# A change to a kernel

A Trainium2 kernel in raw Bass. Each change is traced through the code before it is run; then its result is given, and at the end why.

## The inputs

From the reference program:

~~~python
D_MODEL = 1024
BATCH = 1
SEQ = 512
DEPTH = 2
DEC_BATCH = 8
DEC_SEQ = 1
PAST_LEN = 2048
PAGE_SIZE = 128
N_A_LAYERS = DEPTH // 2
N_B_LAYERS = DEPTH - N_A_LAYERS
H_A = 4
DK_A = D_MODEL // 2 // H_A
DV_A = D_MODEL // H_A
QK_A = H_A * DK_A
VW_A = H_A * DV_A
GATE_RANK = 16
GATE_TAU = 16.0
GLA_CHUNK = 32
IN_A = 2 * QK_A + 2 * VW_A + GATE_RANK
H_B = 8
DH_B = D_MODEL // (2 * H_B)
DV_B = 2 * DH_B
KW_B = H_B * 2 * DH_B
VW_B = H_B * DV_B
Q_BLOCK = 128
N_EXPERTS = 16
N_GROUPS = 4
EXPERTS_PER_GROUP = N_EXPERTS // N_GROUPS
TOP_K = 2
D_FF_EXPERT = D_MODEL // 2
DEEPNORM_ALPHA = (2.0 * DEPTH) ** 0.25
DEEPNORM_BETA = (8.0 * DEPTH) ** -0.25
LN_EPS = 1e-5
RMS_EPS = 1e-6
NEG_BIG = -1e30
kernel_name = 'yoco_gla_diffattn_grouped_moe_step'
~~~

The reference program's inputs, by name, type and shape:

~~~text
x_prompt: float32 [1, 512, 1024]
x_sample: float32 [8, 1, 1024]
c_prompt: float32 [1, 1024]
c_sample: float32 [8, 1024]
state_gla: float32 [1, 8, 4, 128, 256]
cache_k: float32 [160, 128, 8, 128]
cache_v: float32 [160, 128, 8, 128]
page_table: int32 [8, 16]
w_ada: float32 [2, 1024, 6144]
b_ada: float32 [2, 6144]
ln_mix_g: float32 [2, 1024]
ln_mix_b: float32 [2, 1024]
ln_ffn_g: float32 [2, 1024]
ln_ffn_b: float32 [2, 1024]
w_in_a: float32 [1, 1024, 3088]
w_gate_up_a: float32 [1, 16, 512]
b_gate_a: float32 [1, 512]
gn_a: float32 [1, 256]
w_o_a: float32 [1, 1024, 1024]
w_ada_kv: float32 [1024, 2048]
b_ada_kv: float32 [2048]
w_kv: float32 [1024, 2048]
w_q_b: float32 [1, 1024, 1024]
lam_q1: float32 [1, 64]
lam_k1: float32 [1, 64]
lam_q2: float32 [1, 64]
lam_k2: float32 [1, 64]
subln_b: float32 [1, 128]
w_o_b: float32 [1, 1024, 1024]
w_router: float32 [1024, 16]
b_router: float32 [16]
w_exp_gate: float32 [2, 16, 1024, 512]
w_exp_up: float32 [2, 16, 1024, 512]
w_exp_down: float32 [2, 16, 512, 1024]
~~~

## The kernel

This version passes the check below. Parts that the changes do not touch are left out, as marked.

~~~python
import math
from contextlib import ExitStack, nullcontext
import numpy as np
import concourse.bass as bass
from concourse import mybir
F32 = mybir.dt.float32
I32 = mybir.dt.int32
ALU = mybir.AluOpType
ACT = mybir.ActivationFunctionType
AX = mybir.AxisListType
P = 128
D = 1024
KT = D // P
SEQ, NS = 512, 8
TOK = SEQ + NS
TILES = [(i, P) for i in range(SEQ // P)] + [(SEQ // P, NS)]
NTT = len(TILES)
PAST, PAGE = 2048, 128
PAGES = PAST // PAGE
HA, DKA, DVA, CH = 4, 128, 256, 32
HB, DHB, DVB = 8, 64, 128
# ... lines 22 to 27 left out
SLOT_TILES = (2 * TOK + NE * (P - 1)) // P
SLOTS = SLOT_TILES * P
MORE = SLOT_TILES - NE
# ... lines 31 to 34 left out
def m_semaphore(nc, name):
    s = nc.alloc_semaphore(name=name)
    held.append(s)
    return nullcontext(s)
# ... lines 39 to 47 left out
def allocate(nc, ctx):
    m = Mem()
    def sb(name, shape, dt=F32):
        return ctx.enter_context(nc.sbuf_tensor(name, shape, dt))
    m.x = sb("x_res", [P, NTT, D])
    m.xt = sb("xt", [P, KT, SEQ + 32])
    m.M = sb("arena_m", [P, 8 * D])
    m.mod = m.M[:, 0:6 * D].rearrange("p (s v n) -> p s v n", v=3, n=D)
    m.lnr = view(m.M, 6 * D, 2, D)
    m.ident = sb("ident", [P, P])
# ... lines 58 to 68 left out
    m.ct = view(m.small, 224, KT, 32)
    m.W = sb("arena_w", [P, 24576])
    m.R = sb("arena_r", [P, 9984])
    m.ps = [ctx.enter_context(nc.psum_tensor(f"ps{i}", [P, 512], F32)) for i in range(8)]
    m.psd = lambda n: m.ps[n]
    m.modD = nc.dram_tensor("mod_rows", (NVEC, NS + 1, D), F32).ap()
    m.xmD = nc.dram_tensor("xm_rows", (TOK, D), F32).ap()
# ... lines 76 to 80 left out
def view(t, off, *shape):
    n = int(np.prod(shape))
    v = t[:, off:off + n]
    if len(shape) == 2:
        return v.rearrange("p (a b) -> p a b", b=shape[1])
    if len(shape) == 3:
        return v.rearrange("p (a b c) -> p a b c", b=shape[1], c=shape[2])
    return v
def wait(eng, sem, value):
    if not isinstance(value, int) or value > 0:
        eng.wait_ge(sem, value)
def first_chunks(nc, ctx, m, name, src):
    m.wr = [view(m.W, u * 4096, KT, 512) for u in range(2)]
    return [(m.wr[c], src.rearrange("(p k) n -> p k n", k=KT)[:, :, c * 512:(c + 1) * 512],
             ctx.enter_context(m_semaphore(nc, f"{name}_w_in{c}"))) for c in range(2)]
def stage_constants(nc, ctx, m):
    s_z = ctx.enter_context(m_semaphore(nc, "const_filled"))
    s_id = ctx.enter_context(m_semaphore(nc, "ident_ok"))
    with nc.Block() as block:
        @block.gpsimd
        def _(g):
            nc.gpsimd.memset(m.ident[:, :], 0.0).then_inc(s_z, 1)
            nc.gpsimd.memset(m.ones[:, :], 1.0)
            nc.gpsimd.memset(m.mv[:, :, :], 1.0)
            nc.gpsimd.memset(m.xt[:, :, TOK:SEQ + 32], 0.0)
            g.wait_ge(s_z, 1)
            nc.gpsimd.affine_select(out=m.ident[:, :], in_=m.ident[:, :], compare_op=ALU.not_equal, fill=1.0,
                                    base=0, pattern=[[-1, P]], channel_multiplier=1).then_inc(s_id, 1)
        @block.vector
        def _(v):
            v.wait_ge(s_id, 1)
            nc.vector.tensor_reduce(out=m.fold[:, :], in_=m.ident[:, :].rearrange("p (g r) -> p r g", r=32), axis=AX.X, op=ALU.add)
def sample_parts(nc, m, bank, lhs, w):
    for k in range(KT):
        g = k % 4
        last = nc.tensor.matmul(bank[32 * g:32 * g + 32, :], lhs[:, k, :], w[:, k, :], start=(k < 4), stop=(k >= 4),
                                tile_position=(0, 32 * g))
# ... lines 118 to 120 left out
class Ada:
    COLS = 4 * 512
    STEPS = KT // 2
    def __init__(self, nc, ctx, m, a, name, groups, bufs, bias, rows, banks):
        sem = lambda n: ctx.enter_context(m_semaphore(nc, f"{name}_ada_{n}"))
        self.nc, self.m, self.groups = nc, m, groups
        self.bufs = [view(b, 0, 2, self.COLS) for b in bufs]
        self.bias, self.rows, self.banks = bias, rows, banks
        self.w_in = [sem(f"w_in{u}") for u in range(len(bufs))]
        self.b_in, self.used, self.mm, self.ev = (sem(n) for n in ("b_in", "used", "mm", "ev"))
        self.stored = [sem(f"stored{u}") for u in range(len(rows))]
# ... lines 132 to 137 left out
    def load(self, sp, s):
        n, q, u = s // self.STEPS, s % self.STEPS, s % len(self.bufs)
        if q == 0:
            wait(sp, self.mm, n)
            sp.dma_start(self.bias, self.src[n][1].unsqueeze(0)).then_inc(self.b_in, 16)
        wait(sp, self.used, s - len(self.bufs) + 1)
        sp.dma_start(self.bufs[u], self.src[n][0][:, 2 * q:2 * q + 2, :]).then_inc(self.w_in[u], 16)
    def product(self, pe, s):
        n, q, u = s // self.STEPS, s % self.STEPS, s % len(self.bufs)
        bank = self.banks[n % len(self.banks)]
        pe.wait_ge(self.w_in[u], 16 * (s // len(self.bufs) + 1))
        if q == 0:
            wait(pe, self.ev, n - len(self.banks) + 1)
            pe.wait_ge(self.b_in, 16 * n + 16)
            for g in range(4):
                self.nc.tensor.matmul(bank[32 * g:32 * g + 32, :], self.m.ones[0:1, 0:32], self.bias[:, 512 * g:512 * g + 512],
                                      start=True, stop=False, tile_position=(0, 32 * g))
        for k in range(2):
            for g in range(4):
                last = self.nc.tensor.matmul(bank[32 * g:32 * g + 32, :], self.m.ct[:, 2 * q + k, :],
                                             self.bufs[u][:, k, 512 * g:512 * g + 512], start=False,
                                             stop=(q == self.STEPS - 1 and k == 1), tile_position=(0, 32 * g))
        last.then_inc(self.used, 1)
        if q == self.STEPS - 1:
            pe.wait_ge(self.used, s + 1)
            pe.nop().then_inc(self.mm, 1)
    def evacuate(self, eng, copy, n):
        u = n % len(self.rows)
        eng.wait_ge(self.mm, n + 1)
        wait(eng, self.stored[u], 64 * (n // len(self.rows)))
        copy(self.rows[u], self.banks[n % len(self.banks)][:, :]).then_inc(self.ev, 1)
    def store(self, eng, n):
        eng.wait_ge(self.ev, n + 1)
        for g in range(4):
            eng.dma_start(self.m.modD[self.groups[n] + g // 2, :, (g % 2) * 512:(g % 2 + 1) * 512],
                          self.rows[n % len(self.rows)][32 * g:32 * g + NS + 1, :]).then_inc(self.stored[n % len(self.rows)], 16)
    def finish(self, eng):
        for u in range(len(self.rows)):
            wait(eng, self.stored[u], 64 * ((len(self.groups) + len(self.rows) - 1 - u) // len(self.rows)))
# ... lines 177 to 194 stand in the diff
        def _(pe):
            pe.wait_ge(c_in, 32)
            for k in range(KT):
                last = nc.tensor.transpose(m.ps[0][:, k * 16:k * 16 + NS + 1],
                                           crow.rearrange("b (p k) -> b k p", k=KT)[:, k, :],
# ... lines 200 to 218 stand in the diff
def stage_modulate(nc, ctx, m, name, vec, nvec, have=0, x_in=None, keep_rows=False, ahead=()):
    sem = lambda n: ctx.enter_context(m_semaphore(nc, f"{name}_{n}"))
    mod_in, gate_in, xm_ok, tr, cp = (sem(n) for n in ("mod_in", "gate_in", "xm_ok", "transposed", "copied"))
    rows_out = [sem(f"rows_out{u}") for u in range(2)]
    xm = [m.R[:, u * D:(u + 1) * D] for u in range(2)]
    with nc.Block() as block:
        @block.sync
        def _(sp):
            if not have:
                modulation_rows(sp, m, vec, 0, 2, mod_in)
            if have < nvec == 3:
                modulation_rows(sp, m, vec, 2, 3, gate_in)
            for buf, src, loaded in ahead:
                sp.dma_start(buf, src).then_inc(loaded, 16)
            if keep_rows:
                for i, r in TILES:
                    sp.wait_ge(xm_ok, i + 1)
                    sp.dma_start(m.xmD[i * P:i * P + r, :], xm[i % 2][0:r, :]).then_inc(rows_out[i % 2], 16)
                for u in range(2):
                    sp.wait_ge(rows_out[u], 16 * ((NTT + 1 - u) // 2))
            if have < nvec == 3:
                sp.wait_ge(gate_in, 32)
        @block.vector
        def _(v):
            if not have:
                v.wait_ge(mod_in, 32)
            if x_in is not None:
                v.wait_ge(x_in, 32)
            for i, r in TILES:
                kind = i // (NTT - 1)
# ... lines 249 to 257 left out
        def _(pe):
            for i, r in TILES:
# ... lines 260 to 262 left out
                for k in range(KT):
                    last = nc.tensor.transpose(m.ps[4 * (i % 2) + k // 4][:, (k % 4) * P:(k % 4) * P + r],
                                               xm[i % 2][0:r, :].rearrange("t (p k) -> t k p", k=KT)[:, k, :],
                                               m.ident[0:r, 0:r])
                last.then_inc(tr, 1)
        @block.scalar
        def _(s):
            for i, r in TILES:
                s.wait_ge(tr, i + 1)
                for n in range(2):
                    last = nc.scalar.copy(m.xt[:, 4 * n:4 * n + 4, i * P:i * P + r],
                                          m.ps[4 * (i % 2) + n][:, :].rearrange("p (k t) -> p k t", t=P)[:, :, 0:r])
                last.then_inc(cp, 1)
def stage_gla_project(nc, ctx, m, a, ahead):
    sem = lambda n: ctx.enter_context(m_semaphore(nc, f"glap_{n}"))
# ... lines 278 to 282 left out
    m.v = view(m.W, 8192, NTT, D)
    m.r = view(m.W, 13312, NTT, D)
    m.q = view(m.W, 18432, HA, TOK)
    m.k = view(m.W, 18432 + HA * TOK, HA, TOK)
    m.g = m.R[:, 0:HA * TOK]
    m.gp, m.gs = view(m.R, 0, SEQ // P, HA, P), view(m.R, HA * SEQ, HA, NS)
    t1 = m.R[:, HA * TOK:2 * HA * TOK]
    wgd = view(m.R, 2 * HA * TOK, KT, 16)
    wgu = m.R[0:16, 2 * HA * TOK + 128:2 * HA * TOK + 640]
    gd = m.R[0:16, 2 * HA * TOK + 640:2 * HA * TOK + 640 + TOK]
    bg = m.small[:, 0:HA]
    w_src = a["w_in_a"][0].rearrange("(p k) n -> p k n", k=KT)
    ada = Ada(nc, ctx, m, a, "glap", [2, 4, 12, 6], [m.M[:, u * 4096:(u + 1) * 4096] for u in range(2)], m.R[0:1, 7680:7680 + Ada.COLS],
              [m.R[:, 6656 + 512 * u:7168 + 512 * u] for u in range(2)], [m.ps[6], m.ps[7], m.ps[2], m.ps[3]])
    with nc.Block() as block:
        @block.sync
        def _(sp):
            ada_next = {2: range(0, 5), 3: range(5, 9), 4: range(9, 13), 5: range(13, 16)}
            for c in range(1, 6):
                if c >= 2:
                    for step in ada_next[c]:
                        ada.load(sp, step)
# ... lines 305 to 315 left out
        def _(pe):
            for c in range(2):
                pe.wait_ge(w_in[c], 16)
                for h in range(HA):
# ... lines 320 to 322 left out
                    for k in range(KT):
                        w = m.wr[c][:, k, h * P:(h + 1) * P]
                        nc.tensor.matmul(m.ps[n % 2][:, :], w, m.xt[:, k, 0:SEQ], start=(k == 0), stop=(k == KT - 1))
                        last = nc.tensor.matmul(m.ps[2 + n % 2][:, 0:NS], w, m.xt[:, k, SEQ:TOK],
                                                start=(k == 0), stop=(k == KT - 1))
                    last.then_inc(qk_mm, 1)
                    ada.product(pe, n)
            pe.wait_ge(g_in, 48)
            pe.wait_ge(qk_ev, 2 * HA)
            for k in range(KT):
                nc.tensor.matmul(m.ps[0][0:16, :], wgd[:, k, :], m.xt[:, k, 0:SEQ], start=(k == 0), stop=(k == KT - 1))
                last = nc.tensor.matmul(m.ps[1][0:16, 0:NS], wgd[:, k, :], m.xt[:, k, SEQ:TOK],
# ... lines 335 to 337 left out
            for h in range(HA):
                if h >= 1:
                    pe.wait_ge(z_ev, h)
                nc.tensor.matmul(m.ps[2][:, :], wgu[:, h * P:(h + 1) * P], gd[:, 0:SEQ], start=True, stop=True)
                nc.tensor.matmul(m.ps[3][:, 0:NS], wgu[:, h * P:(h + 1) * P], gd[:, SEQ:TOK],
                                 start=True, stop=True).then_inc(z_mm, 1)
            for c in range(4):
                pe.wait_ge(w_in[c % 2], 16 * (c // 2 + 2))
                wait(pe, sh_cp, c)
                sample_parts(nc, m, m.ps[0], m.xt[:, :, SEQ:SEQ + 32], m.wr[c % 2]).then_inc(sh_mm, 1)
                for i in range(NTT - 1):
                    n = c * (NTT - 1) + i
                    wait(pe, *((v_ev, n - 3) if n - 4 < 2 * (NTT - 1) else (r_ev, n - 3 - 2 * (NTT - 1))))
                    if n == 2:
                        pe.wait_ge(ada.ev, 2)
                        pe.wait_ge(z_ev, HA)
                    for k in range(KT):
                        last = nc.tensor.matmul(m.ps[4 + n % 4][:, :], m.xt[:, k, i * P:(i + 1) * P],
                                                m.wr[c % 2][:, k, :], start=(k == 0), stop=(k == KT - 1))
                    last.then_inc(vr_mm, 1)
                    if n >= 2 and n < 10:
                        ada.product(pe, 2 * HA + n - 2)
# ... lines 360 to 363 left out
        def _(s):
            for n in range(2 * HA):
                s.wait_ge(qk_mm, n + 1)
                dst = (m.q, m.k)[n // HA]
                scale = DKA ** -0.5 if n < HA else 1.0
                nc.scalar.activation(dst[:, n % HA, 0:SEQ], m.ps[n % 2][:, :], ACT.Copy, scale=scale)
                nc.scalar.activation(dst[:, n % HA, SEQ:TOK], m.ps[2 + n % 2][:, 0:NS], ACT.Copy,
                                     scale=scale).then_inc(qk_ev, 1)
                if n == HA:
                    ada.store(s, 0)
            ada.store(s, 1)
# ... lines 375 to 377 left out
            nc.scalar.activation(t1, t1, ACT.Exp, scale=-1.0).then_inc(ex, 1)
            s.wait_ge(ex, 1)
            nc.scalar.activation(t1, t1, ACT.Ln, bias=1.0).then_inc(ln, 1)
            for c in range(4):
                s.wait_ge(sh_mm, c + 1)
                wait(s, sm_mm, c)
                nc.scalar.copy(shares, m.ps[0][:, :]).then_inc(sh_cp, 1)
# ... lines 385 to 392 left out
                if 1 <= c <= 2:
                    ada.store(s, 1 + c)
            ada.finish(s)
        @block.vector
        def _(v):
            for n in range(2):
                ada.evacuate(v, nc.vector.tensor_copy, n)
            v.wait_ge(gd_mm, 1)
            nc.vector.tensor_copy(gd[:, 0:SEQ], m.ps[0][0:16, :])
            nc.vector.tensor_copy(gd[:, SEQ:TOK], m.ps[1][0:16, 0:NS]).then_inc(gd_ev, 1)
# ... lines 403 to 406 left out
            for c in range(2):
# ... lines 408 to 411 left out
                if c == 1:
                    ada.evacuate(v, nc.vector.tensor_copy, 2)
# ... lines 414 to 419 left out
                    ada.evacuate(v, nc.vector.tensor_copy, 3)
def stage_gla_prompt(nc, ctx, m, a):
    sem = lambda n: ctx.enter_context(m_semaphore(nc, f"gla_{n}"))
    fill_ok, tab_ok, zero_ok = sem("fill_ok"), sem("tab_ok"), sem("zero_ok")
    dif_ok, exp_ok, fac_ok, kl_tr, kl_ok, at_mm, at_ok, ds_mm, s_ok, o_mm, o_ev, s_out = (
        sem(n) for n in ("dif_ok", "exp_ok", "fac_ok", "kl_tr", "kl_ok", "at_mm", "at_ok", "ds_mm", "s_ok", "o_mm",
                         "o_ev", "s_out"))
    y_fill = sem("y_fill")
    NSUB = P // CH
    NTL = SEQ // P
    off = [HA * TOK]
    def take(*shape):
        v = view(m.R, off[0], *shape)
# ... lines 433 to 438 left out
    S = [view(m.W, u * D, HA, DVA) for u in range(2)]
    QM, KM, L1, L2, QE, KL = ([view(m.W, 2 * D + (6 * u + j) * 512, HA, P) for u in range(2)] for j in range(6))
# ... lines 441 to 448 left out
    with nc.Block() as block:
# ... lines 450 to 458 left out
        def _(v):
# ... lines 460 to 480 left out
            def products(i):
# ... lines 482 to 490 left out
                for n, y in enumerate((k, q)):
                    half = halves(L2[u])[:, :, n, :]
                    V.tensor_tensor(half, halves(y)[:, :, n, :], half, ALU.mult)
# ... lines 494 to 530 left out
        def _(s):
            def exponents(i):
# ... lines 533 to 538 left out
                nc.scalar.activation(KM[u], dmid[u], ACT.Exp, scale=-1.0)
# ... lines 540 to 543 left out
            def key_rows(i):
                s.wait_ge(kl_tr, i + 1)
                wait(s, ds_mm, i - 1)
                nc.scalar.copy(kls[i % 2], kl_ps[i % 2]).then_inc(kl_ok, 1)
            def output(i):
                s.wait_ge(o_mm, i + 1)
                for n in range(2):
                    last = nc.scalar.copy(m.v[:, i, n * 512:(n + 1) * 512], m.ps[6 + n][:, :])
# ... lines 552 to 565 left out
        def _(pe):
            def factors(i):
# ... lines 568 to 570 left out
                for h in range(HA):
                    last = nc.tensor.transpose(kl_ps[u][:, h, :], KL[u][:, h, :], m.ident[:, :])
                last.then_inc(kl_tr, 1)
                wait(pe, at_ok, i - 1)
                for h in range(HA):
                    for c in range(NSUB):
                        r = slice(c * CH, (c + 1) * CH)
                        nc.tensor.matmul(at_ps[u][r, h, r], KM[u][:, h, r], QM[u][:, h, r], start=True, stop=True,
                                         tile_position=(0, c * CH))
                    for c in range(0, NSUB, 2):
                        s_, t_ = slice(c * CH, (c + 1) * CH), slice((c + 1) * CH, (c + 2) * CH)
                        nc.tensor.matmul(at_ps[u][s_, h, t_], L1[u][:, h, s_], L1[u][:, h, t_], start=True, stop=True,
                                         tile_position=(0, c * CH))
                for h in range(HA):
                    last = nc.tensor.matmul(at_ps[u][0:P // 2, h, P // 2:P], L2[u][:, h, 0:P // 2], L2[u][:, h, P // 2:P],
                                            start=True, stop=True, tile_position=(0, 0))
# ... lines 587 to 621 left out
def stage_gla_sample(nc, ctx, m, a):
    sem = lambda n: ctx.enter_context(m_semaphore(nc, f"glas_{n}"))
# ... lines 624 to 626 left out
    st = view(m.W, 0, NS * HA, DVA)
    off = HA * TOK
    eg = view(m.R, off, HA, NS)
    qsel = view(m.R, off + 32, HA, NS * NS)
# ... lines 631 to 633 left out
    with nc.Block() as block:
# ... lines 635 to 654 left out
        def _(v):
            nc.vector.memset(qsel, 0.0)
            v.drain()
            nc.vector.tensor_copy(qsel[:, :, 0:NS * NS:NS + 1], m.q[:, :, SEQ:TOK]).then_inc(qs_ok, 1)
            v.wait_ge(eg_ok, 1)
            for b in range(NS):
# ... lines 661 to 665 left out
                for h in range(HA):
                    last = nc.vector.scalar_tensor_tensor(
                        out=st[:, b * HA + h, :], in0=m.ps[2 * (b % 2) + h // 2][:, (h % 2) * DVA:(h % 2 + 1) * DVA],
                        scalar=m.k[:, h, SEQ + b:SEQ + b + 1], in1=st[:, b * HA + h, :], op0=ALU.mult, op1=ALU.add)
# ... lines 670 to 674 left out
        def _(pe):
# ... lines 676 to 685 left out
            for b in range(NS):
# ... lines 687 to 689 left out
                for h in range(HA):
                    last = nc.tensor.matmul(m.ps[4 + h][32 * h:32 * h + NS, 0:DVA], qsel[:, h, b * NS:(b + 1) * NS],
                                            st[:, b * HA + h, :], start=(b == 0), stop=(b == NS - 1),
                                            tile_position=(0, 32 * h))
            last.then_inc(o_mm, 1)
def stage_mix_output(nc, ctx, m, name, groups, gain, gate_r, factor, w_o, ln_rows, gate_vec, next_vec):
    sem = lambda n: ctx.enter_context(m_semaphore(nc, f"{name}_{n}"))
    gn_in, w_in, eps_ok, sq_ok, sd_ok, row_ok, tr, cp, mm, ev, sh_mm, sh_cp = (sem(n) for n in
        ("gn_in", "w_in", "eps_ok", "sq_ok", "sd_ok", "row_ok", "tr", "cp", "mm", "ev", "sh_mm", "sh_cp"))
# ... lines 699 to 704 left out
    w = view(m.W, 0, KT, D)
    order = [TILES[-1]] + TILES[:-1]
    ln = LayerNorm(nc, ctx, m, name)
    with nc.Block() as block:
# ... lines 709 to 723 left out
        def _(s):
            def transposed(s, n):
                i, r = order[n]
                s.wait_ge(tr, n + 1)
                for c in range(2):
                    last = nc.scalar.copy(m.xt[:, 4 * c:4 * c + 4, i * P:i * P + r],
# ... lines 730 to 732 left out
            for n, (i, r) in enumerate(order):
                s.wait_ge(sq_ok, n + 1)
                nc.scalar.activation(ss[0:r, i, :], ss[0:r, i, :], ACT.Sqrt, scale=1.0 / width, bias=m.small[0:r, 500:501]).then_inc(sd_ok, 1)
# ... lines 736 to 739 left out
                if n == 2:
                    s.wait_ge(sh_mm, 1)
                    for c in range(2):
                        last = nc.scalar.copy(shares[c], m.ps[4 + c][:, :])
# ... lines 744 to 749 left out
        def _(v):
# ... lines 751 to 779 left out
            for n, (i, r) in enumerate(order):
                v.wait_ge(mm, n + 1)
                banks = (6, 7) if n == 0 else (4, 5) if n % 2 else (6, 7)
                ln.mixed(v, i, r, [m.ps[b] for b in banks]).then_inc(ev, 1)
                ln.stats(v, i, r)
                if n:
                    ln.shift(v, *order[n - 1])
            ln.shift(v, *order[-1])
        @block.tensor
        def _(pe):
            def transpose(n):
                i, r = order[n]
                pe.wait_ge(row_ok, n + 1)
                wait(pe, cp, n - 1)
                for k in range(KT):
                    last = nc.tensor.transpose(m.ps[2 * (n % 2) + k // 4][:, (k % 4) * P:(k % 4) * P + r],
                                               m.v[0:r, i, :].rearrange("t (p k) -> t k p", k=KT)[:, k, :],
                                               m.ident[0:r, 0:r])
                last.then_inc(tr, 1)
            def project(n):
                i, r = order[n]
                pe.wait_ge(cp, n + 1)
                wait(pe, ev, n - 1)
                for c in range(2):
                    for k in range(KT):
                        last = nc.tensor.matmul(m.ps[(4 if n % 2 else 6) + c][0:r, :], m.xt[:, k, i * P:i * P + r],
# ... lines 806 to 811 left out
            for n in range(2):
                last = sample_parts(nc, m, m.ps[4 + n], m.xt[:, :, SEQ:SEQ + 32], w[:, :, n * 512:(n + 1) * 512])
# ... lines 814 to 823 left out
class LayerNorm:
    def __init__(self, nc, ctx, m, name):
        sem = lambda n: ctx.enter_context(m_semaphore(nc, f"{name}_ln_{n}"))
        self.nc, self.m = nc, m
        self.var_ok, self.sd_ok, self.bias_ok, self.scaled = (sem(n) for n in ("var_ok", "sd_ok", "bias_ok", "scaled"))
        self.gained, self.done = sem("gained"), sem("done")
# ... lines 830 to 853 left out
    def shift(self, v, i, r):
        nc, m = self.nc, self.m
        self.scales += 1
        v.wait_ge(self.scaled, self.scales)
        nc.vector.tensor_tensor(m.x[0:r, i, :], m.x[0:r, i, :], m.lnr[0:r, 0, :], ALU.mult).then_inc(self.gained, 1)
    def offset(self, g, i, r):
# ... lines 860 to 862 left out
        nc.gpsimd.tensor_tensor(m.x[0:r, i, :], m.x[0:r, i, :], m.lnr[0:r, 1, :], ALU.add).then_inc(self.done, 1)
    def scalar(self, s, i, r):
# ... lines 865 to 867 left out
        nc.scalar.activation(m.rs[0:r, 0, i:i + 1], m.mv[0:r, i, 1:2], ACT.Sqrt, bias=m.small[0:r, 501:502]).then_inc(self.sd_ok, 1)
        s.wait_ge(self.bias_ok, self.sds)
        nc.scalar.activation(m.x[0:r, i, :], m.x[0:r, i, :], ACT.Identity, scale=m.rs[0:r, 0, i:i + 1],
                             bias=m.rs[0:r, 1, i:i + 1]).then_inc(self.scaled, 1)
def expert_weights(nc, ctx, m, l, a):
    return [(n, [view(m.W, (2 * j + u) * 4096, k, 4096 // k) for u in range(2)], a[f"w_exp_{n}"][l],
             [ctx.enter_context(m_semaphore(nc, f"moe{l}_{n}_in{u}")) for u in range(2)], k)
            for j, (n, k) in enumerate((("gate", KT), ("up", KT), ("down", FF // P)))]
def load_expert(sp, m, weights, tile, u, free=None):
# ... lines 877 to 882 left out
def stage_route(nc, ctx, m, l, a, weights):
    sem = lambda n: ctx.enter_context(m_semaphore(nc, f"route{l}_{n}"))
    w_in, ln_in, tab, mm, ev, sel_ok, rk_mm, hot_ok, idx_mm, tri_ok = (sem(n) for n in
        ("w_in", "ln_in", "tab", "mm", "ev", "sel_ok", "rk_mm", "hot_ok", "idx_mm", "tri_ok"))
    ex_ok, wz_ok, sh_mm, sh_cp = (sem(n) for n in ("ex_ok", "wz_ok", "sh_mm", "sh_cp"))
    off = [2 * D]
    def take(*shape):
        v = view(m.R, off[0], *shape)
# ... lines 891 to 893 left out
    shares = take(1, SEQ + 32)[:, 0, :]
    before = take(NTT + 1, NE)
# ... lines 896 to 914 left out
    with nc.Block() as block:
# ... lines 916 to 970 left out
        def _(s):
            s.wait_ge(sh_mm, 1)
            nc.scalar.copy(shares[:, 0:SEQ], m.ps[0][:, :]).then_inc(sh_cp, 1)
            s.wait_ge(ev, 1)
            nc.scalar.activation(E, L, ACT.Exp).then_inc(ex_ok, 1)
        @block.vector
        def _(v):
# ... lines 978 to 988 left out
            V.tensor_copy(shares[:, SEQ:SEQ + 32], m.ps[1][:, 0:32]).then_inc(sh_cp, 1)
# ... lines 990 to 998 left out
            V.tensor_tensor(L, L, bc(A1), ALU.subtract).then_inc(ev, 1)
# ... lines 1000 to 1078 left out
            half = MORE // 2
# ... lines 1080 to 1102 left out
def stage_experts(nc, ctx, m, l, weights):
    sem = lambda n: ctx.enter_context(m_semaphore(nc, f"moe{l}_{n}"))
    x_in, y_out = ([sem(f"{n}{u}") for u in range(2)] for n in ("x_in", "y_out"))
    x_tr, x_cp, gu_mm, zeroed, e_ok, h_ok, h_tr, h_cp, d_mm, y_v, y_s = (sem(n) for n in
# ... lines 1107 to 1130 left out
    with nc.Block() as block:
# ... lines 1132 to 1142 left out
        def _(g):
            def step(i, u, t):
                if t is None or t >= 2:
                    g.wait_ge(x_tr, 2 * i + u - 1)
                nc.gpsimd.tensor_copy(ixc[u], m.idx[:, bass.ds(2 * i + u, 1)])
                g.drain()
                g.indirect_dma_start(out=xg[u], out_offset=None, in_=m.xmD,
                                     in_offset=bass.IndirectOffsetOnAxis(ap=ixc[u], axis=0)).then_inc(x_in[u], 16)
# ... lines 1151 to 1154 left out
        def _(pe):
            def x_transpose(i, u, first):
                pe.wait_ge(x_in[u], 16 * i + 16)
# ... lines 1158 to 1162 left out
                last.then_inc(x_tr, 1)
# ... lines 1164 to 1170 left out
            def both_halves(done, full, product):
                product(0).then_inc(done, 1)
                with pe.If_ne(full.val, 0):
                    product(1).then_inc(done, 1)
                with pe.Else():
                    pe.nop().then_inc(done, 1)
            def is_full(tile):
                return pe.value_load(m.full[0:1, tile], min_val=0, max_val=1)
            def down(u, n, wd_value, full):
# ... lines 1180 to 1183 left out
                def product(a):
                    for k in range(FT):
                        for c in range(2):
                            at = 64 * (a if c == 0 else 1 - a)
                            last = nc.tensor.matmul(psy[c][at:at + 64, :], ht[u][:, k, 64 * (1 - a):64 * (2 - a)],
                                                    wd[u][:, k, c * 512:(c + 1) * 512],
                                                    start=(k == 0), stop=(k == FT - 1), tile_position=(0, at))
                    return last
                both_halves(d_mm, full, product)
            def step(i, u, t):
# ... lines 1194 to 1200 left out
                def product(a):
                    for k in range(KT):
                        for ps, w, at in ((psg, wg, 64 * a), (psu, wu, 64 * (1 - a))):
                            last = nc.tensor.matmul(ps[at:at + 64, :], xgt[u][:, k, 64 * a:64 * (a + 1)], w[u][:, k, :],
                                                    start=(k == 0), stop=(k == KT - 1), tile_position=(0, at))
                    return last
# ... lines 1207 to 1221 left out
        def _(s):
            def x_copy(u, n):
                s.wait_ge(x_tr, n + 1)
                wait(s, gu_mm, 2 * n - 2)
                for c in range(2):
                    last = nc.scalar.copy(xgt[u][:, 4 * c:4 * c + 4, :], pst[c][:, :].rearrange("p (k t) -> p k t", t=P))
                last.then_inc(x_cp, 1)
            def h_copy(u, n):
                s.wait_ge(h_tr, n + 1)
                wait(s, d_mm, 2 * n - 2)
                nc.scalar.copy(ht[u], psh[:, :].rearrange("p (k t) -> p k t", t=P)).then_inc(h_cp, 1)
            def y_store(u, n, done):
                s.wait_ge(d_mm, 2 * n + 2)
                wait(s, y_out[u], done)
                nc.scalar.copy(ys[u][0:64, 512:1024], psy[1][64:128, :])
                nc.scalar.copy(ys[u][64:128, 512:1024], psy[1][0:64, :]).then_inc(y_s, 1)
# ... lines 1238 to 1240 left out
            def step(i, u, t):
# ... lines 1242 to 1249 left out
                if t != LAST:
                    x_copy(1 - u, n + 1)
                if t != 0:
                    y_store(1 - u, n - 1, 16 * (i + u - 1))
            x_copy(0, 0)
# ... lines 1255 to 1258 left out
        def _(v):
# ... lines 1260 to 1263 left out
            def y_copy(u, n, done):
                v.wait_ge(d_mm, 2 * n + 2)
                wait(v, y_out[u], done)
# ... lines 1267 to 1277 left out
def stage_combine(nc, ctx, m, l, a, stores=None, next_vec=None, ada_groups=()):
    sem = lambda n: ctx.enter_context(m_semaphore(nc, f"comb{l}_{n}"))
# ... lines 1280 to 1284 left out
    ada = ada_groups and Ada(nc, ctx, m, a, f"comb{l}", ada_groups, [m.W[:, u * 4096:(u + 1) * 4096] for u in range(4)],
                             m.R[0:1, 7 * D:9 * D], [m.R[:, 4 * D + 512 * u:4 * D + 512 * (u + 1)] for u in range(2)],
                             [m.ps[0], m.ps[1]])
    with nc.Block() as block:
        @block.tensor
        def _(pe):
            for step in range(len(ada_groups) * Ada.STEPS):
                ada.product(pe, step)
        @block.gpsimd
        def _(g):
            for i, r in TILES:
# ... lines 1296 to 1301 left out
                if i >= 3:
                    ln.offset(g, *TILES[i - 3])
            for i, r in TILES[-3:]:
                ln.offset(g, i, r)
        @block.vector
        def _(v):
            nc.vector.memset(m.small[:, 501:502], LN_EPS).then_inc(w_ok, 1)
            for i, r in TILES:
# ... lines 1310 to 1316 left out
                if i:
                    ln.shift(v, *TILES[i - 1])
            ln.shift(v, *TILES[-1])
        @block.scalar
        def _(s):
            def weigh(i, r):
                s.wait_ge(y_in[i % 2], 32 * (i // 2 + 1))
                y1 = y[i % 2][0]
                nc.scalar.activation(y1[0:r, :], y1[0:r, :], ACT.Copy, scale=m.wts[0:r, 0, i:i + 1]).then_inc(y1_ok, 1)
            s.wait_ge(w_ok, 1)
            weigh(*TILES[0])
            for i, r in TILES:
                if i + 1 < NTT:
                    weigh(*TILES[i + 1])
                ln.scalar(s, i, r)
            for n in range(len(ada_groups)):
                ada.evacuate(s, nc.scalar.copy, n)
                ada.store(s, n)
            if ada_groups:
                ada.finish(s)
        @block.sync
        def _(sp):
            for step in range(len(ada_groups) * Ada.STEPS):
                ada.load(sp, step)
# ... lines 1341 to 1343 left out
            if stores is not None:
                for i, r in TILES:
                    sp.wait_ge(ln.done, i + 1)
# ... lines 1347 to 1350 left out
def stage_shared_kv(nc, ctx, m, a, ahead, next_vec):
    sem = lambda n: ctx.enter_context(m_semaphore(nc, f"kv_{n}"))
    w_in = [loaded for _, _, loaded in ahead]
    mm, ev, out, mod_in = sem("mm"), sem("ev"), sem("stored"), sem("next_mod_in")
    sh_mm, sh_cp, sm_mm, sm_ev = (sem(n) for n in ("sh_mm", "sh_cp", "sm_mm", "sm_ev"))
    shares = m.R[:, 6144:6656]
    m.kk = view(m.W, 13312, NTT, D)
    m.vv = view(m.W, 18432, NTT, D)
    w_src = a["w_kv"].rearrange("(p k) n -> p k n", k=KT)
    with nc.Block() as block:
        @block.sync
        def _(sp):
# ... lines 1363 to 1366 left out
            for j, (t, name) in enumerate(((m.kk, "k"), (m.vv, "v"))):
                sp.wait_ge(ev, 2 * (NTT - 1) * (j + 1))
# ... lines 1369 to 1375 left out
        def _(pe):
            for c in range(4):
                pe.wait_ge(w_in[c % 2], 16 * (c // 2 + 1))
                wait(pe, sh_cp, c)
                sample_parts(nc, m, m.ps[0], m.xt[:, :, SEQ:SEQ + 32], m.wr[c % 2]).then_inc(sh_mm, 1)
                for i in range(NTT - 1):
                    n = c * (NTT - 1) + i
                    wait(pe, ev, n - 3)
                    for k in range(KT):
                        last = nc.tensor.matmul(m.ps[4 + n % 4][:, :], m.xt[:, k, i * P:(i + 1) * P],
# ... lines 1386 to 1391 left out
        def _(s):
            for c in range(4):
                s.wait_ge(sh_mm, c + 1)
                wait(s, sm_mm, c)
                nc.scalar.copy(shares, m.ps[0][:, :]).then_inc(sh_cp, 1)
                s.wait_ge(sm_mm, c + 1)
                nc.scalar.copy((m.kk, m.vv)[c // 2][0:NS, NTT - 1, (c % 2) * 512:(c % 2 + 1) * 512],
                               m.ps[1][0:NS, :]).then_inc(sm_ev, 1)
        @block.vector
        def _(v):
            for c in range(4):
                for i in range(NTT - 1):
                    n = c * (NTT - 1) + i
                    v.wait_ge(mm, n + 1)
                    nc.vector.tensor_copy((m.kk, m.vv)[c // 2][:, i, (c % 2) * 512:(c % 2 + 1) * 512],
                                          m.ps[4 + n % 4][:, :]).then_inc(ev, 1)
def stage_queries(nc, ctx, m, a, ahead):
    sem = lambda n: ctx.enter_context(m_semaphore(nc, f"q_{n}"))
    w_in = [loaded for _, _, loaded in ahead]
    mm, ev, smm, sev, qs_out, l_in, l_sum, l_exp, l_row, l_mm, tab0, tab1, tab2, tab3 = (sem(n) for n in
        ("mm", "ev", "smm", "sev", "qs_out", "l_in", "l_sum", "l_exp", "l_row", "l_mm", "tab0", "tab1", "tab2", "tab3"))
    m.qt = view(m.R, 0, HB, SEQ)
# ... lines 1414 to 1416 left out
    C, CP, GRP, NP = 2 * HB, 32, 4, PAGES + 1
    m.sample_at = 23552
    nd = m.W[:, m.sample_at + 580:m.sample_at + 580 + PAGES]
    m.bt = view(m.W, m.sample_at + NP * C, NP, C)
    m.lw = view(m.W, m.sample_at + 600, GRP, CP)
# ... lines 1422 to 1434 left out
    with nc.Block() as block:
# ... lines 1436 to 1445 left out
        def _(g):
            nc.gpsimd.iota(m.dist, pattern=[[1, SEQ]], base=P - SEQ, channel_multiplier=-1,
                           allow_small_or_imprecise_dtypes=True).then_inc(tab0, 1)
            g.wait_ge(tab0, 1)
            nc.gpsimd.affine_select(out=m.dist, in_=m.dist, compare_op=ALU.is_ge, fill=NEG, base=SEQ - P,
                                    pattern=[[-1, SEQ]], channel_multiplier=1).then_inc(tab1, 1)
# ... lines 1452 to 1475 left out
        def _(pe):
            for c in range(2):
                pe.wait_ge(w_in[c], 16)
                for j in range(4):
                    n = 4 * c + j
                    wait(pe, ev, n - 1)
                    for k in range(KT):
                        last = nc.tensor.matmul(m.ps[n % 2][:, :], m.wr[c][:, k, j * P:(j + 1) * P], m.xt[:, k, 0:SEQ],
# ... lines 1484 to 1486 left out
                sample_parts(nc, m, m.ps[5], m.xt[:, :, SEQ:SEQ + 32], m.wr[c]).then_inc(sh_mm, 1)
# ... lines 1488 to 1492 left out
        def _(s):
            for n in range(HB):
                s.wait_ge(mm, n + 1)
                nc.scalar.activation(m.qt[:, n, :], m.ps[n % 2][:, :], ACT.Copy, scale=DHB ** -0.5).then_inc(ev, 1)
            for c in range(2):
                s.wait_ge(smm, c + 1)
                nc.scalar.activation(qs[:, c * 512:(c + 1) * 512], m.ps[2 + c][0:NS, :], ACT.Copy,
                                     scale=DHB ** -0.5).then_inc(sev, 1)
# ... lines 1501 to 1530 left out
def stage_attention(nc, ctx, m, a):
    sem = lambda n: ctx.enter_context(m_semaphore(nc, f"at_{n}"))
# ... lines 1533 to 1544 left out
    NQ = SEQ // P
    C, CP = 2 * HB, 32
    NP = PAGES + 1
    base = 4608
    khr = view(m.R, base, NQ, P)
# ... lines 1550 to 1560 left out
    xtf = m.xt[:, :, :].rearrange("p k t -> p (k t)")
# ... lines 1562 to 1564 left out
    NV, NPOOL = NP - len(g_pages), len(g_pages)
# ... lines 1566 to 1568 left out
    S, BT, lw = view(m.W, o1, NP, C), m.bt, m.lw
# ... lines 1570 to 1574 left out
    PR = view(m.R, base + 1536, NP, CP)
# ... lines 1576 to 1579 left out
    def seqs(eng, body):
        body(0)
        body(1)
        with eng.Fori(2, NS - 1) as b:
            body(b)
        body(NS - 1)
    with nc.Block() as block:
# ... lines 1587 to 1645 left out
        def _(pe):
            def k_transpose(h):
                pe.wait_ge(kr_ok, h + 1)
                wait(pe, kt_ok, h)
                for j in range(NQ):
                    last = nc.tensor.transpose(KT_B[:, j * P:(j + 1) * P], khr[:, j, :], m.ident[:, :])
                last.then_inc(k_tr, 1)
            def finish(u, i, h):
                pe.wait_ge(c_ok, u + 1)
                wait(pe, c_cp, u)
                for j in range(i + 1):
                    last = nc.tensor.transpose(CT_B[:, j * P:(j + 1) * P], SP[i % 2][0][:, j * P:(j + 1) * P], m.ident[:, :])
                last.then_inc(c_tr, 1)
                pe.wait_ge(c_cp, u + 1)
                wait(pe, o_ev, u)
                for j in range(i + 1):
                    last = nc.tensor.matmul(O_B[:, (i % 2) * DVB:(i % 2 + 1) * DVB], ct[i % 2][:, j * P:(j + 1) * P],
                                            m.vv[:, j, bass.ds(h * DVB, DVB)], start=(j == 0), stop=(j == i))
                last.then_inc(o_mm, 1)
            def values(b, p):
                half = p % 2
# ... lines 1667 to 1669 left out
                bufs = vp[2 * half:2 * half + 2]
# ... lines 1671 to 1674 left out
                elif isinstance(b, int) and b == NS - 1 and p >= 2:
                    pe.wait_ge(v_in[half], 32 * (VG // 2 * b + 2))
                else:
                    pe.wait_ge(v_in[half], 32 * (VG // 2 * b + p // 2 + 1))
                for n in range(2):
                    c = slice(n * 512, (n + 1) * 512)
                    for j in (2 * p, 2 * p + 1):
                        g = j % GRP
                        last = nc.tensor.matmul(PSO[n][g * CP:(g + 1) * CP, :], PR[:, j, :], bufs[j % 2][:, c],
                                                start=(j < GRP), stop=(j >= PAGES - GRP and g > 0), tile_position=(0, g * CP))
                if p == VG - 1:
                    pe.wait_ge(vn_in, 16 * b + 16)
                    for n in range(2):
                        last = nc.tensor.matmul(PSO[n][0:CP, :], PR[:, PAGES, :], vn[:, n * 512:(n + 1) * 512],
                                                start=False, stop=True, tile_position=(0, 0))
# ... lines 1690 to 1696 left out
            def softmax(b):
                pe.wait_ge(mx_ok, b + 1)
                nc.tensor.transpose(MISC[0:C, 0:P], m1, m.ident[:, :]).then_inc(mx_tr, 1)
# ... lines 1700 to 1703 left out
            def body(b):
                st = isinstance(b, int)
                for i in range(NQ):
# ... lines 1707 to 1721 left out
                    if i:
                        finish(u - 1, i - 1, b)
# ... lines 1724 to 1728 left out
                finish(NQ * b + NQ - 1, NQ - 1, b)
# ... lines 1730 to 1737 left out
        def _(s):
            def stage(h):
                wait(s, k_tr, h)
                nc.scalar.copy(khr, m.kk[:, 0:NQ, bass.ds(h * P, P)]).then_inc(kr_ok, 1)
            def q_copy(h):
                wait(s, sc_mm, NQ * h)
                nc.scalar.copy(qh, m.qt[:, bass.ds(h, 1), :].rearrange("p a t -> p (a t)"))
            def k_copy(h):
                s.wait_ge(k_tr, h + 1)
                nc.scalar.copy(kth, KT_B[:, :]).then_inc(kt_ok, 1)
            def c_copy(u, i):
                s.wait_ge(c_tr, u + 1)
                wait(s, o_mm, u - 1)
                nc.scalar.copy(ct[i % 2][:, 0:(i + 1) * P], CT_B[:, 0:(i + 1) * P]).then_inc(c_cp, 1)
            def row_out(b):
                s.wait_ge(or_mm, b + 1)
                wait(s, o_out, 16 * b)
                for n in range(2):
                    last = nc.scalar.copy(orow[:, n * 512:(n + 1) * 512], SC_B[n][0:1, :])
# ... lines 1757 to 1759 left out
            def body(b):
                st = isinstance(b, int)
                for i in range(NQ):
# ... lines 1763 to 1766 left out
                    for j in range(2):
                        x = SP[i % 2][j][:, 0:(i + 1) * P]
                        last = nc.scalar.activation(x, x, ACT.Exp, bias=mx[i % 2][:, j:j + 1], accum_out=ls[i % 2][:, j:j + 1])
# ... lines 1770 to 1789 left out
        def _(v):
# ... lines 1791 to 1805 left out
            def unit(b, i):
# ... lines 1807 to 1810 left out
                for j in range(2):
                    V.scalar_tensor_tensor(out=SP[i % 2][j][:, 0:w], in0=m.dist[:, SEQ - w:SEQ], scalar=m.slope[:, bass.ds(b, 1)],
# ... lines 1813 to 1824 left out
            def sum_page(b, j):
# ... lines 1826 to 1829 left out
                else:
                    v.wait_ge(dp_ok, NV * b + j // 4 + 1)
# ... lines 1832 to 1841 left out
            def body(b):
# ... lines 1843 to 1865 left out
                v.wait_ge(mx_tr, b + 1)
                V.tensor_reduce(out=mr, in_=MISC[0:C, 0:P], axis=AX.X, op=ALU.max)
                v.drain()
                V.tensor_scalar(dg, m.ident[0:C, 0:C], mr, None, ALU.mult).then_inc(mr_ok, 1)
                keep(NQ * b + NQ - 2, NQ - 2, b)
                v.wait_ge(mb_mm, b + 1)
                V.tensor_tensor(S, S, MISC[:, P:P + C].unsqueeze(1).to_broadcast([P, NP, C]), ALU.subtract).then_inc(sh_ok, 1)
                if not (st and b == 0):
                    fold(b - 1)
                v.wait_ge(e_ok, b + 1)
                V.tensor_reduce(out=lsum, in_=PR[:, :, 0:C].rearrange("p j c -> p c j"), axis=AX.X, op=ALU.add)
                v.drain()
                V.tensor_copy(lw[:, :, 0:C], lsum.unsqueeze(1).to_broadcast([P, GRP, C])).then_inc(l_ok, 1)
                v.wait_ge(l_mm, b + 1)
                V.reciprocal(cf, MISC[:, 160:161])
                v.drain()
                V.tensor_tensor(cf, cf, m.coef, ALU.mult)
                v.drain()
            seqs(v, body)
            keep(HB * NQ - 1, NQ - 1, HB - 1)
            fold(NS - 1)
            v.drain()
            V.memset(m.xt[:, :, TOK:SEQ + 32], 0.0)
OUTS = [("y_prompt", (1, SEQ, D)), ("y_sample", (NS, 1, D)), ("s_prompt", (1, 1, HA, DKA, DVA)),
        ("s_sample", (1, NS, HA, DKA, DVA)), ("k_prompt", (1, SEQ // PAGE, PAGE, HB, 2 * DHB)),
        ("v_prompt", (1, SEQ // PAGE, PAGE, HB, DVB)), ("k_sample", (NS, 1, HB, 2 * DHB)),
        ("v_sample", (NS, 1, HB, DVB))]
def build(nc, a):
    held.clear()
    with ExitStack() as ctx:
# ... lines 1896 to 1904 stand in the diff
        stage_mix_output(nc, ctx, m, "glao", HA, a["gn_a"][0], True, 1.0, a["w_o_a"][0],
                         (a["ln_mix_g"][0], a["ln_mix_b"][0]), 2, 3)
        free_semaphores(nc)
        stage_modulate(nc, ctx, m, "ffn0", 3, 3, have=2, keep_rows=True)
        weights = expert_weights(nc, ctx, m, 0, a)
        stage_route(nc, ctx, m, 0, a, weights)
        stage_experts(nc, ctx, m, 0, weights)
        stage_combine(nc, ctx, m, 0, a, next_vec=12, ada_groups=(8, 10))
        free_semaphores(nc)
        w_first = first_chunks(nc, ctx, m, "kv", a["w_kv"])
        stage_modulate(nc, ctx, m, "kvm", 12, 2, have=2, ahead=w_first)
        stage_shared_kv(nc, ctx, m, a, w_first, 6)
        w_first = first_chunks(nc, ctx, m, "q", a["w_q_b"][0])
        stage_modulate(nc, ctx, m, "mix1", 6, 3, have=3, ahead=w_first)
        stage_queries(nc, ctx, m, a, w_first)
        stage_attention(nc, ctx, m, a)
        free_semaphores(nc)
        stage_mix_output(nc, ctx, m, "diffo", HB, a["subln_b"][0], False, 1.0 - LAM_INIT, a["w_o_b"][0],
                         (a["ln_mix_g"][1], a["ln_mix_b"][1]), None, 9)
        stage_modulate(nc, ctx, m, "ffn1", 9, 3, have=2, keep_rows=True)
        weights = expert_weights(nc, ctx, m, 1, a)
        stage_route(nc, ctx, m, 1, a, weights)
        stage_experts(nc, ctx, m, 1, weights)
        stage_combine(nc, ctx, m, 1, a, stores=(a["y_prompt"], a["y_sample"]))
def kernel(**inputs):
    import numpy as _np
    import concourse.bacc as _bacc
    from concourse import mybir as _mybir
    from concourse.bass_utils import run_bass_kernel_spmd as _run
    nc = _bacc.Bacc("TRN2", target_bir_lowering=False, num_devices=1)
# ... lines 1935 to 1944 left out
~~~

## The check

Each version is built for the chip and then run in the instruction-level simulator with its race detector on. The run must end, and the outputs must be finite and agree with the reference within bounds. A version can fail by a data race, a semaphore race, a deadlock, NaN or inf, wrong values, a read of memory that it has not written, or a refusal by the build. The simulator fills memory that was never written with NaN and refuses most reads of bytes that still belong to an earlier tile.

## Change 1, to the kernel above

~~~diff
--- before.py
+++ after.py
@@ -177,18 +177,27 @@
 def stage_ada(nc, ctx, m, a, load_x, ahead):
     sem = lambda n: ctx.enter_context(m_semaphore(nc, n))
     c_in, ct_ps, ct_ok, zeroed = sem("c_in"), sem("ct_ps"), sem("ct_ok"), sem("ct_zeroed")
+    x_in, x_tr, x_cp0, x_cp1, vec_mm, vec_ok, vec1_ok = (sem(n) for n in
+        ("x_in", "x_tr", "x_cp0", "x_cp1", "vec_mm", "vec_ok", "vec1_ok"))
     crow = m.R[0:NS + 1, 0:D]
     ada = Ada(nc, ctx, m, a, "mix0", [0], [m.W[:, (2 + u) * 4096:(3 + u) * 4096] for u in range(4)], m.R[0:1, D:3 * D],
               [m.R[:, 3 * D:3 * D + 512]], [m.ps[1]])
+    rows = ada.rows[0]
+    NV = 2 * (NS + 1)
+    vec_ps = m.ps[0][:, 0:KT * NV].rearrange("p (k n) -> p k n", n=NV)
+    vec = view(m.R, 4 * D, KT, NV)
+    half = Ada.STEPS // 2
     with nc.Block() as block:
         @block.sync
         def _(sp):
             sp.dma_start(crow[0:NS, :], a["c_sample"]).then_inc(c_in, 16)
             sp.dma_start(m.R[NS:NS + 1, 0:D], a["c_prompt"]).then_inc(c_in, 16)
-            for q in range(Ada.STEPS):
+            for q in range(half):
                 ada.load(sp, q)
-            sp.dma_start(m.x[:, 0:NTT - 1, :], load_x[0].rearrange("b (i p) n -> p (b i) n", p=P)).then_inc(load_x[2], 16)
-            sp.dma_start(m.x[0:NS, NTT - 1, :], load_x[1].rearrange("b s n -> (b s) n")).then_inc(load_x[2], 16)
+            sp.dma_start(m.x[:, 0:NTT - 1, :], load_x[0].rearrange("b (i p) n -> p (b i) n", p=P)).then_inc(x_in, 16)
+            sp.dma_start(m.x[0:NS, NTT - 1, :], load_x[1].rearrange("b s n -> (b s) n")).then_inc(x_in, 16)
+            for q in range(half, Ada.STEPS):
+                ada.load(sp, q)
             for buf, src, loaded in ahead:
                 sp.dma_start(buf, src).then_inc(loaded, 16)
         @block.tensor
@@ -200,19 +209,65 @@
                                            m.ident[0:NS + 1, 0:NS + 1])
             last.then_inc(ct_ps, 1)
             pe.wait_ge(ct_ok, 1)
-            for q in range(Ada.STEPS):
+            for q in range(half):
                 ada.product(pe, q)
+            pe.wait_ge(x_in, 32)
+            for i, r in TILES:
+                wait(pe, x_cp0, i - 2)
+                wait(pe, x_cp1, i - 2)
+                for k in range(KT):
+                    last = nc.tensor.transpose(m.ps[2 + 2 * (i % 3) + k // 4][:, (k % 4) * P:(k % 4) * P + r],
+                                               m.x[0:r, i, :].rearrange("t (p k) -> t k p", k=KT)[:, k, :], m.ident[0:r, 0:r])
+                last.then_inc(x_tr, 1)
+            for q in range(half, Ada.STEPS):
+                ada.product(pe, q)
+            pe.wait_ge(ada.ev, 1)
+            columns = rows.rearrange("p (j k) -> p k j", k=KT)
+            picks = m.ident[:, :].rearrange("p (v h r) -> p h v r", v=2, h=2)
+            for k in range(KT):
+                for h in range(2):
+                    last = nc.tensor.matmul(vec_ps[64 * h:64 * h + 64, k, :].rearrange("p (v b) -> p v b", v=2), columns[:, k, :],
+                                            picks[:, h, :, 0:NS + 1], start=True, stop=True, tile_position=(0, 64 * h))
+            last.then_inc(vec_mm, 1)
+        def x_copy(eng, copy, done, i, r, c):
+            eng.wait_ge(x_tr, i + 1)
+            copy(m.xt[:, 4 * c:4 * c + 4, i * P:i * P + r],
+                 m.ps[2 + 2 * (i % 3) + c][:, :].rearrange("p (k t) -> p k t", t=P)[:, :, 0:r]).then_inc(done, 1)
+        shift = lambda k: vec[:, k, NS:NS + 1]
+        scale = lambda k: vec[:, k, NV - 1:NV]
         @block.vector
         def _(v):
             nc.vector.memset(m.ct, 0.0).then_inc(zeroed, 1)
             v.wait_ge(zeroed, 1)
             v.wait_ge(ct_ps, 1)
             nc.vector.tensor_copy(m.ct[:, :, 0:NS + 1], m.ps[0][:, 0:16 * KT].rearrange("p (k c) -> p k c", c=16)[:, :, 0:NS + 1]).then_inc(ct_ok, 1)
+            for i, r in TILES:
+                x_copy(v, nc.vector.tensor_copy, x_cp1, i, r, 1)
+            v.wait_ge(vec_mm, 1)
+            nc.vector.tensor_scalar(vec[:, :, NS + 1:NV], vec_ps[:, :, NS + 1:NV], 1.0, None, ALU.add).then_inc(vec1_ok, 1)
+            v.wait_ge(vec_ok, 1)
+            v.wait_ge(vec1_ok, 1)
+            v.wait_ge(x_cp0, NTT)
+            v.wait_ge(x_cp1, NTT)
+            for k in range(3, KT):
+                nc.vector.tensor_scalar(m.xt[:, k, 0:SEQ], m.xt[:, k, 0:SEQ], scale(k), shift(k), ALU.mult, ALU.add)
+            own = m.xt[:, :, SEQ:TOK]
+            nc.vector.tensor_tensor(own, own, vec[:, :, NS + 1:NV - 1], ALU.mult)
+            v.drain()
+            nc.vector.tensor_tensor(own, own, vec[:, :, 0:NS], ALU.add)
         @block.scalar
         def _(s):
+            for i, r in TILES:
+                x_copy(s, nc.scalar.copy, x_cp0, i, r, 0)
             ada.evacuate(s, nc.scalar.copy, 0)
-            ada.store(s, 0)
-            ada.finish(s)
+            s.wait_ge(vec_mm, 1)
+            nc.scalar.copy(vec[:, :, 0:NS + 1], vec_ps[:, :, 0:NS + 1]).then_inc(vec_ok, 1)
+            s.wait_ge(vec_ok, 1)
+            s.wait_ge(vec1_ok, 1)
+            s.wait_ge(x_cp0, NTT)
+            s.wait_ge(x_cp1, NTT)
+            for k in range(3):
+                nc.scalar.activation(m.xt[:, k, 0:SEQ], m.xt[:, k, 0:SEQ], ACT.Identity, scale=scale(k), bias=shift(k))
 def modulation_rows(sp, m, vec, v0, v1, done):
     sp.dma_start(m.mod[0:NS, 1, v0:v1, :], m.modD[vec + v0:vec + v1, 0:NS, :].rearrange("v b n -> b v n")).then_inc(done, 16)
     sp.dma_start(m.mod[:, 0, v0:v1, :], m.modD[vec + v0:vec + v1, NS, :].partition_broadcast(P)).then_inc(done, 16)
@@ -1896,9 +1951,7 @@
         m = allocate(nc, ctx)
         stage_constants(nc, ctx, m)
         w_first = first_chunks(nc, ctx, m, "glap", a["w_in_a"][0])
-        x_in = ctx.enter_context(m_semaphore(nc, "x_in"))
-        stage_ada(nc, ctx, m, a, (a["x_prompt"], a["x_sample"], x_in), w_first)
-        stage_modulate(nc, ctx, m, "mix0", 0, 2, x_in=x_in)
+        stage_ada(nc, ctx, m, a, (a["x_prompt"], a["x_sample"]), w_first)
         stage_gla_project(nc, ctx, m, a, w_first)
         stage_gla_prompt(nc, ctx, m, a)
         stage_gla_sample(nc, ctx, m, a)
~~~

### Trace

1. Hunks in order.
 - Head of `stage_ada`: seven semaphores are added (`x_in`, `x_tr`, `x_cp0`, `x_cp1`, `vec_mm`, `vec_ok`, `vec1_ok`), plus `rows` = `m.R[:, 3072:3584]`, `vec_ps` = `m.ps[0][:, 0:144]` as (8, 18), `vec` = `m.R[:, 4096:4240]`, and `half` = 2.
 - Sync: loads 0..1, then the two x DMAs on `x_in`, then loads 2..3, then `ahead`.
 - Tensor: products 0..1, transposes of x into banks 2..7, products 2..3, then 16 matmuls into bank 0.
 - Vector and Scalar: each copies half of `m.xt`; each evacuates half of `vec_ps`; then both modulate `m.xt`.
 - `ada.store` and `ada.finish` go.
 - `build`: the `x_in` of the caller and `stage_modulate "mix0"` go.

2. Loads. `load` waits `used >= s - 3`, which is at most 0 for s = 0..3, so `wait` emits nothing. At q = 0 `wait(sp, self.mm, 0)` also emits nothing. The x DMAs therefore sit between loads without blocking. They share `x_in`, and the only wait is for 32, the full sum of both, which satisfies the DMA rule that only the full count means landed. `ahead` keeps its own semaphores, waited on in the next stage.

3. Can the transposes of x clobber a bank still being read? i=0 uses banks 2,3; i=1 uses 4,5; i=2 uses 6,7; i=3 uses 2,3; i=4 uses 4,5. The waits are `x_cp0`/`x_cp1 >= i - 2`: none for i=0..2, 1 at i=3 (tile 0 copied), 2 at i=4 (tile 1 copied). Each semaphore has one incrementing engine, in order. Scalar reads bank 2+2(i%3), Vector reads bank 3+2(i%3), so tile copies never share a bank. Closed by `wait(pe, x_cp1, i - 2)` and its twin.

4. The accumulation in bank 1 is split by these transposes. Do they clear its bits? The zero region is one 2 KiB bank, and they write banks 2..7 only. Bank 1 keeps its partial sums; products 2 and 3 use `start=False`. Step 3 of `product` waits `used >= 4` and raises `mm`. Closed.

5. Deadlock walk. Vector does the `ct` copy first and raises `ct_ok`, then waits `x_tr` 1..5. Scalar waits `x_tr` 1..5, then `mm >= 1`. Tensor raises `x_tr` 1..3 with no copy wait, and 4 and 5 after copies of tiles 0 and 1. Then products, `mm`, Scalar evacuates, `ev` = 1, Tensor runs the vector matmuls and raises `vec_mm`. Scalar then waits `vec1_ok`, which Vector raises before it waits `vec_ok`; Scalar raises `vec_ok` before it waits `vec1_ok`. No cycle. In `evacuate`, the `stored` value is 0, so the removed store leaves no wait unmet.

6. Index mapping of the vector matmuls. Bank 1 partition 32g+b holds row b of column block g; the former `store` placed g//2 as the vector and g%2 as the half. `picks` splits ident columns as v*64 + h*32 + r, so column (v, b) picks partition 32(2v+h)+b. `columns[:, k, :]` takes columns 8j+k, j=0..63. Output partition 64h+j therefore holds feature 512h+8j+k = 8(64h+j)+k. The x transposes use `"t (p k) -> t k p"`, feature 8p+k at partition p. These agree for h=0,k=0 (p=0: feature 0), h=1,k=3 (p=64: 515), and h=1,k=7 (p=127: 1023).

7. Are all contracted rows finite? `m.ct` is zeroed over 32 columns, then 9 are filled; each product writes 32 partitions per group and the bias covers them too, so all 128 partitions of bank 1 are written over 512 columns, and `evacuate` copies the whole bank. Zeros of the identity meet finite values. No NaN enters. Tensor reads `rows` only after `pe.wait_ge(ada.ev, 1)`.

8. Operand legality. The stationary operand is [128, 64] with step 8, the moving one [128, 2, 9], the output 64 partitions at 0 or 64 with `tile_position=(0, 64 * h)`, matching the start partition. Each matmul is a complete group with `start=True, stop=True`, so clearing bits in the bank loses no sum. Columns 18k..18k+17 are disjoint. The earlier `crow` transposes in bank 0 were copied before `ct_ok`, which Tensor waited on. Closed.

9. Evacuation of `vec_ps`. Both Vector (`vec_ps[:, :, NS + 1:NV]`) and Scalar (`vec_ps[:, :, 0:NS + 1]`) wait only on `vec_mm >= 1` and then read bank 0, all quadrants. Nothing orders these two. Does this fail? The bytes are disjoint and both are reads; their writes to `vec` are disjoint columns 9..17 and 0..8. As a memory race there is none. The Trainium skill's PSUM page, however, says that two engines touching one bank × quadrant at once raises `PSUM_COLLISION`, reads against reads included. That is a real hardware hazard here. Whether the simulator's detector counts two reads as a conflict is not shown by any printed line. It stays open as the main risk.

10. Modulation. Shift of the prompt is index 8 (v=0, b=8), scale is 17 = NV-1; Vector adds 1 to columns 9..17, so scale is 1+s. Samples use 9..16 and 0..7, matching `NS + 1:NV - 1` and `0:NS`. Row 8 of `crow` is `c_prompt`. Scalar changes k=0..2, Vector k=3..7 over 0:512; k=3 was written by Scalar, covered by `v.wait_ge(x_cp0, NTT)`. `own` spans columns 512:520, disjoint from the 0:SEQ writes on Scalar. Between the two `own` operations stands `v.drain()`. The consecutive `tensor_scalar` calls touch different k.

11. Same-engine reads after writes. Scalar reads `vec` written by itself after `vec_ok`, and `m.xt` after `x_cp0 >= 5`; Vector waits `vec1_ok` and `x_cp1` likewise. In-place operands have identical start and shape, not a shifted overlap. The [P,1] scale and bias pointers are both fp32, a form `LayerNorm.scalar` also has.

12. What the removed modulation left behind. It wrote `m.xt` columns 0..519, now written here; pad columns 520..543 come from `stage_constants`. `modD` rows 0 and 1 lose their writer, and the removed call with vector 0 was their printed reader; the later calls name 3, 12, 6, 9. The `m.mod` load for vector 0 went with it; `glap` next uses `m.M` as weight buffers. `m.x` arrival is covered by the Tensor wait on `x_in` before the Block ends. Semaphore total falls: `mix0` had seven and the caller one, against seven added.

13. Weighing. Order, counts, mapping and initialisation all close. The riskiest access is the pair of reads of bank 0 after `vec_mm`. By data they are read against read, and the writes behind them are ordered by `v.wait_ge(vec_mm, 1)` and `s.wait_ge(vec_mm, 1)`. If a failure comes, it is a bank conflict there; a pass is the likelier forecast.

Verdict before the run: it passes the check (chance of passing: 71 in 100).

### Result

The version failed with a data race.

~~~text
PsumBankConflict: PSUM bank conflict (core 0): Activation READ(ps0) and the earlier DVE READ(ps0) both use PSUM bank 0, partitions 0-31, and nothing orders them: the earlier instruction is DVE instruction #9 and engine Activation is only synchronized with DVE instructions through #5.
Prior Instruction I-225 : DVE TensorScalarPtr wait:S[vec_mm]>=1 out=[dt.float32@arena_r_set+4105:[[9984, 128], [18, 8], [1, 9]]] in=[dt.float32@ps0_set+9:[[512, 128], [18, 8], [1, 9]], 1] op0=AluOpType.add reverse0=False op1=AluOpType.bypass reverse1=False apply_transpose=False is_tensor_scalar_addr=False is_scalar_tensor_tensor=False is_tensor_tensor_scan=False negate_second_output=False  update:S[vec1_ok]++1
Current Instruction I-253 : ACT TensorCopy wait:S[vec_mm]>=1 out=[dt.float32@arena_r_set+4096:[[9984, 128], [18, 8], [1, 9]]] in=[dt.float32@ps0_set:[[512, 128], [18, 8], [1, 9]]]  update:S[vec_ok]++1
~~~

## Trying a fix

Step 9 found this fault: DVE I-225 and Activation I-253 are its two reads of `ps0`, released alike by `vec_mm`, and Activation is synchronized with DVE only through #5, short of #9. Waiting for `vec1_ok` before Scalar's copy supplies the missing order with an existing semaphore.

~~~diff
--- before.py
+++ after.py
@@ -262,7 +262,7 @@
             ada.evacuate(s, nc.scalar.copy, 0)
             s.wait_ge(vec_mm, 1)
+            s.wait_ge(vec1_ok, 1)
             nc.scalar.copy(vec[:, :, 0:NS + 1], vec_ps[:, :, 0:NS + 1]).then_inc(vec_ok, 1)
             s.wait_ge(vec_ok, 1)
-            s.wait_ge(vec1_ok, 1)
             s.wait_ge(x_cp0, NTT)
             s.wait_ge(x_cp1, NTT)
~~~

Scalar now reads bank 0 only after Vector's read has completed. Vector raises `vec1_ok` before it waits for `vec_ok`, so the moved wait closes no cycle, and no count changes. The tile copies already use separate banks. What remains is a second fault that the stop hid, in the modulation of `m.xt` or in a left-out reader of something the removed stage wrote; a pass is clearly likelier. Chance of passing: 88 in 100.

The patched version passed the check.

The pass confirms that the moved wait orders Scalar's read of bank 0 after Vector's; the patched version was not run on a chip. The patch cures the fault and adds no semaphore. What it gives up is the overlap of the two evacuations of `vec_ps`, and that overlap was itself the conflict. Scalar still copies its own half, and the rest of the change stays as it was.

## Why change 1 failed

Two engines may not access one PSUM bank × 32-partition quadrant unordered, reads against reads included, whatever the columns. The rule comes from the message and from the Trainium skill's PSUM page.

Before the change, Vector alone read bank 0 in `stage_ada`, for `m.ct`, while Scalar evacuated bank 1.

A chip would be exposed to harm: the page measured `PSUM_COLLISION` and wrong data for overlapping ScalarE and VectorE reads. This pair was not run on a chip.

The trace in hindsight. Step 9 found the exact pair and cited the rule that reads against reads collide. It left the outcome to whether the detector counts two reads. The printed check does not name bank conflicts, but it runs with the race detector on, and the result counts this one as a data race.

Step 13 still named the pair as the riskiest access, yet said that order closes, which is false for these two reads, and weighed the pair with "By data they are read against read". Disjoint bytes and disjoint `vec` columns answer a different question. The two waits on `vec_mm` that it named do order each read after Tensor's matmuls, but they release both readers at once.

Step 3 applied the right test to `x_copy`, where `c` gives each engine its own bank of a tile. The patched version gives the reads of bank 0 an order instead.

To carry over. When a change lets two engines access one PSUM bank, as when Scalar and Vector split its evacuation, check that the accesses are ordered or that they use different banks or quadrants; disjoint columns and a shared wait on the matmul do not separate them.
